# A change to a kernel

A Trainium2 kernel in raw Bass. Each change is traced through the code before it is run; then its result is given, and at the end why.

## The inputs

From the reference program:

~~~python
D_MODEL = 1024
BATCH = 1
SEQ = 512
DEPTH = 2
N_MIXERS = 2
ALPHA = (2 * DEPTH) ** 0.25
BETA = (8 * DEPTH) ** -0.25
LN_EPS = 1e-5
N_A = (DEPTH + 1) // 2
N_B = DEPTH // 2
D_FF = 2816
ML_HEADS = 4
ML_DQK = D_MODEL // (2 * ML_HEADS)
ML_DV = D_MODEL // ML_HEADS
ML_QK = ML_HEADS * ML_DQK
ML_PROJ = 2 * ML_QK + 2 * D_MODEL + 4 * ML_HEADS
CHUNK = 64
HEAD_DIM = 64
N_Q_HEADS = D_MODEL // HEAD_DIM
N_KV_HEADS = 4
GROUP = N_Q_HEADS // N_KV_HEADS
WINDOW = 128
BLOCK = 128
AT_PROJ = (N_Q_HEADS + 2 * N_KV_HEADS) * HEAD_DIM
MASK_VALUE = -1e30
HG_HEADS = 4
HG_DIM = 128
HG_WIDTH = HG_HEADS * HG_DIM
HG_CHUNK = 64
NSA_HEADS = 8
NSA_KV_HEADS = 2
NSA_GROUP = NSA_HEADS // NSA_KV_HEADS
NSA_DIM = 64
NSA_WIDTH = NSA_HEADS * NSA_DIM
NSA_KV_WIDTH = NSA_KV_HEADS * NSA_DIM
CMP_LEN = 32
CMP_STRIDE = 16
CMP_HIDDEN = 256
SLC_LEN = 64
SLC_TOP = 16
SLC_QBLOCK = 32
WINDOW_2 = 512
SWA_QBLOCK = 128
N_BRANCH = 3
MIX_WIDTH = HG_WIDTH + NSA_WIDTH
ROPE_THETA = 10000.0
def setup_inputs(seed=0):
    out = dict(first_inputs(seed))
    for name, value in second_inputs(seed + 1).items():
        if name != "x":
            out[name + "_2"] = value
    return out
def setup_inputs(seed=0):
    import zlib
    import numpy as np
    out = dict(_drawn_inputs(seed))
    spreads = {}
    factors = {'ml_norm_g': 8.0,
     'at_sink': 8.0,
     'hg_lb_logits_2': 8.0,
     'q_gain_2': 7.082,
     'k_gain_2': 7.718,
     'cmp_pe_k_2': 7.852}
    for name, (base, spread) in spreads.items():
        noise = np.random.default_rng([zlib.crc32(name.encode()), seed]).standard_normal(out[name].shape)
        drawn = base * np.exp(spread * noise) if base else spread * noise
        out[name] = __import__('jax').numpy.asarray(drawn.astype(out[name].dtype))
    for name, factor in factors.items():
        out[name] = (out[name] * factor).astype(out[name].dtype)
    return out
~~~

## The kernel

This version passes the check below. Parts that the changes do not touch are left out, as marked.

~~~python
from contextlib import ExitStack
import numpy as np
import concourse.bass as bass
from concourse import mybir
P = 128
T = 512
D = 1024
KD = D // P
FF = 2816
KF = FF // P
ALPHA = 4 ** 0.25
LN_EPS = 1e-5
# ... lines 13 to 21 left out
AX = mybir.AxisListType.X
F32 = mybir.dt.float32
# ... lines 24 to 31 stand in the diff
V_SINK = 16
V_LB = 32
# ... lines 34 to 71 left out
    at, spans = 0, {}
# ... lines 73 to 85 left out
    def up(self, name, *key, by=1):
        self.n[name] = self.n.get(name, 0) + by
        self.value[name, key] = self.n[name]
        return self.sem(name), by
    def also(self, name, *key):
        self.value[name, key] = self.n[name]
    def at(self, name, *key):
        return self.sem(name), self.value[name, key] if self.known else 1
# ... lines 94 to 104 left out
def along(ap, n):
    return ap[:, :, None].broadcast_to([ap.shape[0], ap.shape[1], n])
def blocks(ap, f=P):
    return ap.rearrange("p (i f) -> p i f", f=f)
# ... lines 109 to 117 left out
        self.up, self.at, self.also = self.tally.up, self.tally.at, self.tally.also
        sb = self.sb = lambda name, shape, dt=F32, scope=ctx: scope.enter_context(nc.sbuf_tensor(name, shape, dt))
        self.ps = ctx.enter_context(nc.psum_tensor("ps", [P, 8, 512], F32))
# ... lines 121 to 126 left out
        self.vc = sb("vc", [P, V_N])
        self.res = sb("res", [P, P])
        self.ident = self.res[:, :]
        self.tmps = sb("tmp", [P, 5, T])
        self.tmp = [self.tmps[:, i, :] for i in range(5)]
        self.z = [self.tmps[:, 2 * i:2 * i + 2, :].rearrange("p a n -> p (a n)") for i in range(2)]
        self.rows = sb("rows", [P, 2, D])
# ... lines 134 to 138 left out
    def bank(self, i):
        return self.ps[:, i, :]
# ... lines 141 to 221 left out
class Norm:
    def __init__(self, c, n, kind, by, first, row=None, then=None):
        self.c, self.n, self.kind, self.by, self.row, self.then = c, n, kind, by, row, then
# ... lines 225 to 229 left out
    def bank(self, h, i):
        return self.c.bank(self.banks[h] + i)
# ... lines 232 to 256 left out
        ins = t.matmul(b, xl[:, k, sl], wh, start=False, stop=k == self.k - 1)
# ... lines 258 to 354 left out
    def scale_v(self, v, i):
        c, n = self.c, self.n
        x, st = c.xr[:, i, :], c.st[:, i, :]
        H = lambda ap, h: ap[:, 4 * P * h:4 * P * h + 4 * P]
# ... lines 359 to 433 left out
        a.activation(c.tmp[4], x, SQUARE, accum_out=st[:, 2 * h:2 * h + 1]).then_inc(*c.up("nsq", n, h, i))
# ... lines 435 to 520 left out
        self.c, self.s, self.u0, self.before, self.hh, self.hl = c, s, u0, before, hh, hl
        self.nm = nm.start(u0 + 2 * KF, KF)
    def bank(self, j, i):
        return self.c.bank((2 * j + i) % 4 + (self.before.banks[1] if self.before and j < 2 else 0))
# ... lines 525 to 576 left out
        self.nm = nm.start(u0, KD)
# ... lines 578 to 588 left out
class Mlstm:
# ... lines 590 to 592 left out
        self.c, self.u0, self.before = c, u0, before
        def sb(name, shape):
            return c.sb("m" + name, shape, F32, scope)
        self.q, self.k = [sb(f"q{i}", [P, T]) for i in range(2)], [sb(f"k{i}", [P, T]) for i in range(2)]
        self.v = [sb(f"v{i}", [P, 4, 2 * P]) for i in range(2)]
        self.og, self.hs = sb("o", [P, 8, T]), sb("h", [P, 8, T])
        self.tb = sb("tb", [P, 4 * P])
        self.le, self.ge, self.one, self.mean256 = (self.tb[:, i * P:(i + 1) * P] for i in range(4))
        self.nM, self.nm, self.fx = (sb(f"r{i}", [64, T])[:, :] for i in range(3))
        self.att = sb("at", [P, 4 * 64])
# ... lines 603 to 616 left out
        def put(slot, chunk, *steps):
            chunk += 4 * slot
            place.setdefault(chunk, []).extend(steps)
# ... lines 620 to 653 left out
    def bank(p):
        return p if p < 4 else p % 2
# ... lines 656 to 661 left out
        up, at = c.up, c.at
# ... lines 663 to 724 left out
    def scalar(self, a_):
        c, a = self.c, a_
        up, at = c.up, c.at
        g, f, e1, e2 = c.tmp[0:4]
        for kind, *x in self.steps:
# ... lines 730 to 774 left out
            elif kind == "qk":
                n, i = x
                s, _, (lo, hi) = self.keys(n, i)
                w, bias = self.wt[i % 2], self.att[:, s * 64 + 32 * (n % 2) + n // 2:s * 64 + 32 * (n % 2) + n // 2 + 1]
# ... lines 779 to 812 left out
        up, at = c.up, c.at
# ... lines 814 to 904 left out
        up, at = c.up, c.at
# ... lines 906 to 924 left out
class Window:
    units = 12 + KD
    blocks = [(t, i) for t in range(8) for i in range(4)]
    def __init__(self, c, u0, before, scope):
        self.c, self.u0, self.before = c, u0, before
        def sb(name, shape):
            return c.sb("w" + name, shape, F32, scope)
        self.q, self.k, self.vt = sb("q", [P, 8, T]), sb("k", [P, 2, T]), sb("v", [P, 4, 2 * P])
# ... lines 933 to 942 left out
        up, at = c.up, c.at
        self.before.lead_t(t, self.u0, [c.bank(m) for m in range(4)])
# ... lines 945 to 992 left out
    def scalar(self, a):
        c = self.c
        up, at = c.up, c.at
# ... lines 996 to 1007 left out
        for m in range(n_units + 4):
# ... lines 1009 to 1020 left out
            if 0 <= m - 4:
                n = m - 4
                x, i = self.blocks[n]
                if i == 3:
                    a.wait_ge(*at("wpv", n))
                    a.activation(c.xh[:, x, :], c.bank(6 + x % 2), COPY).then_inc(*up("xh", "w", x))
            if 0 <= m - 3 < n_units:
# ... lines 1028 to 1033 left out
                a.activation(self.pt[n % 2][:, :, 0:w], c.ps[:, 4:6, 0:w], COPY).then_inc(*up("wpt", n))
    def vector(self, v):
        c = self.c
        up, at = c.up, c.at
        v.tensor_scalar(self.nsink[:, :], c.col(V_SINK, 16), -1.0, 1.0, MULT, MULT).then_inc(*up("wns"))
        for p in range(12):
            c.lo(v, self.u0 + p + AHEAD)
            if p in (5, 6):
                v.wait_ge(*at("wturn", "v", p - 5))
                v.tensor_copy(self.vt[:, :, (p - 5) * P:(p - 4) * P], blocks(c.bank(p - 1))).then_inc(*up("wvt", p - 5))
# ... lines 1044 to 1047 left out
        for m in range(n_units + 4):
            if m < n_units:
# ... lines 1050 to 1064 left out
                v.tensor_reduce(sm[:, 0:2], s[:, :, 0:w], AX, MAX, negate=True).then_inc(*up("wmax", n))
# ... lines 1066 to 1068 left out
                v.tensor_tensor(sm[:, 4:6], sm[:, 0:2], c.col(V_SINK + 2 * x, 2), ADD).then_inc(*up("wmax", n, "es"))
            if 0 <= m - 1 < n_units:
# ... lines 1071 to 1073 left out
                v.tensor_tensor(sm[:, 2:4], sm[:, 2:4], sm[:, 4:6], ADD).then_inc(*up("winv", n, "sum"))
                v.wait_ge(*at("winv", n, "sum"))
                v.reciprocal(sm[:, 2:4], sm[:, 2:4]).then_inc(*up("winv", n))
# ... lines 1077 to 1084 left out
        up, at = c.up, c.at
# ... lines 1086 to 1106 left out
class Nsa:
    slots = "KV ck Q H0 cv gt hq0 hf0 HIa hq1 hf1 H1 hq2 hf2 HIb hq3 hf3 HGa HGb".split()
    chunks = {"KV": 1, "Q": 16, "HIa": 8, "HIb": 8, "HGa": 8, "HGb": 8}
    count = {"KV": 4, "Q": 4, "H0": 4, "H1": 4, "HIa": 2, "HIb": 2, "HGa": 2, "HGb": 2}
    banks_of = {"KV": (0, 1, 2, 3), "ck": (4,), "Q": (6, 7, 0, 1), "H0": (5,), "cv": (4,), "gt": (5,), "hq0": (6,), "hf0": (0,),
                "HIa": (1, 0), "hq1": (1,), "hf1": (0,), "H1": (1,), "hq2": (0,), "hf2": (1,), "HIb": (0, 1), "hq3": (0,),
                "hf3": (1,), "HGa": (0, 1), "HGb": (0, 1)}
# ... lines 1114 to 1120 stand in the diff
        self.c, self.l, self.u0, self.before, self.after = c, l, u0, before, after
        early = ExitStack()
        def sb(name, shape, dt=F32, scope=scope):
            return c.sb(f"{name}{l}", shape, dt, scope)
        def ring(name, n, shape, scope=scope):
            return [c.sb(f"{name}{l}{i}", shape, F32, scope) for i in range(n)]
        self.q, self.k, self.v = sb("nq", [P, 4, T]), sb("nk", [P, 2, T]), sb("nv", [P, 4, 2 * P])
# ... lines 1128 to 1134 stand in the diff
        self.ss, self.lbs, self.hgain = sb("hss", [P, 16]), sb("hlb", [P, 32]), sb("hgn", [P, P])
        self.htb = sb("htb", [P, 6 * 32])
        self.pp, self.pt = ring("np", 2, [P, 2, T]), sb("nt", [P, 2, T])
        self.xxh, self.xxl = sb("nxh", [P, 16, 62], F32R), sb("nxl", [P, 16, 62], F32R)
        self.ch, self.hid, self.mats = sb("nch", [62, 2, 2 * P]), sb("nh", [P, 2, 2, 32]), sb("nm", [P, 2, 160])
        self.kct = sb("nkt", [64, P])
        self.pc, self.pct = sb("npc", [P, 4, 64]), sb("npt", [64, T])
# ... lines 1142 to 1153 left out
        self.slot = {name: p for p, name in enumerate(self.slots)}
# ... lines 1155 to 1160 left out
    def turned(self, name, i):
        return 5 if name == "KV" else self.banks_of[name][i]
    def use(self, kind, *a):
        l, x = self.l, lambda name, *k: ("n" + name, self.l, *k)
        if kind == "mm" and a[1] == 0:
            name = self.slots[a[0]]
            if name in ("KV", "Q"):
# ... lines 1168 to 1174 stand in the diff
            done = {"lv": x("lk", *a), "bp": x("bk", *a), "val": ("hsq", l, a[0]), "hz": ("xl", f"n{l}", 4 + a[0])}[kind]
            return [(self.ring[(kind, *a)], done)]
        if kind == "turn":
            return [(5, x("tok"))]
        if kind in ("cs", "ct", "cp"):
            return [(7, {"cs": x("cm", a[0], "mask"), "ct": x("cpt", a[0]), "cp": x("cc", a[0])}[kind])]
        if kind == "h1":
            return [(7, x("hid", a[0]))]
# ... lines 1183 to 1195 left out
    def order(self, chunks):
        place, at, end = {}, self.first, lambda name: self.first[name] + self.chunks.get(name, 4)
# ... lines 1198 to 1209 stand in the diff
        put(38, ("h2", 0))
        put(41, ("hTc",))
        put(end("H1") + 1, ("h1", 1))
        put(end("H1") + 2, ("h2", 1))
        put(end("gt") + 2, ("turn",))
        for h, s in enumerate(self.level_start):
# ... lines 1216 to 1224 left out
        for m in range(32):
# ... lines 1226 to 1229 left out
            if i == 3:
# ... lines 1231 to 1233 left out
                if n % 2:
                    put(s + 2 * m + 4, ("xa", n // 2), turn=1)
        for x, (a, b, d) in enumerate(self.compressed_at):
            put(a, ("cs", x))
            put(b, ("ct", x))
            put(d, ("cp", x))
            put(max(d + 1, s + 2 * (8 * x + 7) + 5), ("xb", x))
        out = []
# ... lines 1242 to 1252 stand in the diff
        s.wait_ge(*c.at(*after))
        s.dma_start(self.gain[:, :, :, :], c.gain[l, :, 0:512].rearrange("p (a b n) -> p a b n", a=2, b=4)).then_inc(*c.up("ngain", l, by=16))
# ... lines 1255 to 1269 left out
        for b, before in self.banks.get(("hz", h), ()):
# ... lines 1271 to 1284 left out
    def tensor(self, t):
        c, l = self.c, self.l
        up, at = c.up, c.at
        for step in self.steps:
            kind, *a = step
            waits = [before for b, before in self.banks.get(step, ()) if before and step != ("mm", 0, 0)]
            later = waits[1:] if kind == "mm" and len(self.banks_of[self.slots[a[0]]]) == 2 else []
# ... lines 1292 to 1294 left out
            if kind == "mm":
# ... lines 1296 to 1324 left out
                elif name[0] == "H":
                    if q == 0:
                        t.wait_ge(*at("nxx", l, int(name[1])))
# ... lines 1328 to 1337 left out
            elif kind == "hT":
                name, i = a
# ... lines 1340 to 1350 stand in the diff
            elif kind == "h2":
                ch, = a
                t.wait_ge(*at("nmats", l))
                t.wait_ge(*at("nhid", l, ch))
                w2 = self.mats[:, ch, 32:160].rearrange("p (h f) -> p h f", h=2)
                for i in range(2):
                    ins = t.matmul(c.bank(7)[0:64, 0:64], self.hid[:, i, :, :].rearrange("p g n -> p (g n)"), w2[:, i, :], start=i == 0, stop=i == 1)
                ins.then_inc(*up("nh2", l, ch))
            elif kind == "hTc":
                t.wait_ge(*at("nhn", l, "kc", "sum"))
                t.transpose(c.bank(7)[:, 0:64], self.kct[:, :], c.ident[0:64, 0:64]).then_inc(*up("nturn", l, "kc"))
            elif kind == "turn":
                t.wait_ge(*at("nev", l, self.slot["gt"]))
                for i in range(4):
                    ins = t.transpose(c.bank(5)[:, i * 32:(i + 1) * 32], self.ao[0:32, i * P:(i + 1) * P], c.ident[0:32, 0:32])
                ins.then_inc(*up("nturn", l, "gt"))
            elif kind == "lv":
# ... lines 1368 to 1374 stand in the diff
                k, q = self.kq[h % 2][:, 0:T], self.kq[h % 2][:, T:2 * T]
                if half >= 32:
# ... lines 1377 to 1385 left out
            elif kind == "bp":
# ... lines 1387 to 1389 left out
                Q = lambda j: self.kq[h % 2][:, T + j * P:T + (j + 1) * P]
# ... lines 1391 to 1394 left out
            elif kind == "val":
# ... lines 1396 to 1398 left out
                for i in range(2):
                    t.wait_ge(*at("nbk", l, h, i))
                    t.wait_ge(*at("nevd" if i else "nev", l, self.slot["HIa" if h < 2 else "HIb"], i))
# ... lines 1402 to 1409 left out
            elif kind == "S":
# ... lines 1411 to 1413 left out
                t.wait_ge(*at("nfm", l, "Q", i))
# ... lines 1415 to 1436 left out
            elif kind == "rt":
# ... lines 1438 to 1446 stand in the diff
                if x == 0:
# ... lines 1448 to 1457 left out
            elif kind == "cp":
                x, = a
                if x == 0:
                    t.wait_ge(*at("ncm", l, "vc"))
                t.wait_ge(*at("ncpt", l, x))
                t.matmul(c.bank(7), self.vcm[:, :], self.pct[:, :], start=True, stop=True).then_inc(*up("ncp", l, x))
    def scalar(self, a):
        c, l = self.c, self.l
        up, at = c.up, c.at
        eps = c.col(V_EPS + 1)
        a.wait_ge(*at("nlb", l, "d"))
        a.activation(self.lbs[:, 4:12], self.lbs[:, 4:12], EXP).then_inc(*up("nlbx", l))
        for step in self.steps:
# ... lines 1471 to 1477 left out
            elif kind == "evac":
# ... lines 1479 to 1483 left out
                if name[:2] in ("HI", "HG"):
                    half = 2 * P * (name[2] == "b")
                    a.wait_ge(*at("nhalf", l, p))
                    if name[:2] == "HI":
                        a.activation(self.hv[:, 0:2, half:half + 2 * P], blocks(b, 2 * P), COPY).then_inc(*up("nev", l, p, 0))
# ... lines 1489 to 1491 left out
                    for i in range(2):
                        if i:
                            a.wait_ge(*at("gemm", "unit", last))
                        a.activation(self.kq[h % 2][:, T * i:T * i + T], c.bank(self.banks_of[name][i]), SILU).then_inc(*up("nev", l, p, i))
                    continue
                a.wait_ge(*at("gemm", "unit", last))
                if name[0] == "h":
                    h = int(name[2])
# ... lines 1500 to 1528 stand in the diff
                dst = (self.k if name == "KV" else self.q)[:, 0:n, i * P:(i + 1) * P]
                a.wait_ge(*at("nhT", l, name, i))
                a.activation(dst, blocks(c.bank(self.turned(name, i))[:, 0:n * P]), COPY,
                             scale=1.0 if name == "KV" else 0.125).then_inc(*up("nfm", l, name, i))
            elif kind == "cmp":
                ch, = x
                a.wait_ge(*at("nxa", l, ch))
                if ch:
                    a.wait_ge(*at("gemm", "unit", self.unit["H0"] + 3))
                a.activation(self.xxh[:, :, :], self.xx, COPY).then_inc(*up("nxh", l, ch))
            elif kind == "h1":
                ch, = x
                a.wait_ge(*at("nturn", l, "H", ch))
                if ch:
                    a.wait_ge(*at("nh2", l, 0))
# ... lines 1544 to 1553 stand in the diff
                a.activation(s, s, SQRT, bias=eps[0:64, :], scale=1.0 / 64).then_inc(*up("hsd", l, "kc"))
            elif kind == "hTc":
                a.wait_ge(*at("nturn", l, "kc"))
                a.activation(self.kc2[:, :], c.bank(7)[:, 0:64], COPY).then_inc(*up("nkc2", l))
            elif kind == "bp":
                h, i = x
                a.wait_ge(*at("nlp", l, h, 8 + i))
                a.wait_ge(*(at("nval", l, h - 1) if h else at("nturn", l, "gt")))
                a.activation(self.ao[:, 384 * i:384 * i + 384], c.bank(self.ring[step])[:, 0:384], COPY).then_inc(*up("nbk", l, h, i))
            elif kind == "val":
# ... lines 1564 to 1566 left out
                if h == 0:
                    a.wait_ge(*at("nhn", l, "kc", "sum"))
                    a.wait_ge(*at("nhn", l, "Q", 3, "sum"))
                else:
                    a.wait_ge(*at("nss", l, h - 1))
                a.activation(self.ho[:, h, :], b, COPY).then_inc(*up("nvo", l, h))
                a.activation(c.tmp[4], b, SQUARE).then_inc(*up("hsq", l, h))
            elif kind == "hr":
# ... lines 1575 to 1577 left out
                a.activation(s, s, SQRT, bias=eps, scale=1.0 / P).then_inc(*up("hsd", l, lo))
            elif kind == "S":
# ... lines 1580 to 1584 left out
                a.wait_ge(*at("nmx", l, m))
                for g in range(2):
                    a.activation(p[:, g, 0:w], c.bank(2 + g)[:, 0:w], EXP, bias=self.top[:, n % 2, i, g:g + 1],
                                 accum_out=self.sums[:, n % 2, i, g:g + 1]).then_inc(*up("nex", l, m, g))
            elif kind == "T":
# ... lines 1590 to 1594 left out
                a.activation(self.pt[:, 0, 0:w], c.bank(2)[:, 0:w], COPY).then_inc(*up("npt0", l, m))
            elif kind == "cs":
                i, = x
                p = self.pc[:, :, :].rearrange("p i (g n) -> p (i g) n", g=2)[:, :, 0:31]
                a.wait_ge(*at("ncm", l, i, "less"))
                a.activation(p, p, EXP).then_inc(*up("ncx", l, i))
            elif kind == "ct":
# ... lines 1602 to 1605 left out
                a.activation(self.pct[:, :], c.bank(7)[0:64, :], COPY).then_inc(*up("ncpt", l, i))
            elif kind == "cp":
                i, = x
                a.wait_ge(*at("ncp", l, i))
                a.wait_ge(*(at("nxb", l, i - 1) if i else at("nhT", l, "Q", 3)))
                a.activation(c.tmp[2], c.bank(7), COPY).then_inc(*up("ncc", l, i))
            elif kind == "rt":
                n, = x
                a.wait_ge(*at("nrt", l, n))
                a.wait_ge(*(at("no", l, n - 1) if n else at("nhn", l, "Q", 3, "sum")))
                a.activation(c.tmp[3], c.bank(7), COPY).then_inc(*up("nrr", l, n))
            elif kind == "store":
                k, = x
                if k == 0:
                    a.wait_ge(*at("gemm", "unit", self.unit["HGb"] + 1))
                a.wait_ge(*(at("nxb", l, k) if k < 4 else at("nhz", l, k - 4)))
# ... lines 1622 to 1633 stand in the diff
        cs = [self.lbs[:, 4 * i:4 * i + 4] for i in range(8)]
        l0, l1 = c.col(V_LB, 4), c.col(V_LB + 4, 4)
        v.tensor_tensor(cs[0], l0, l1, MAX).then_inc(*up("nlb", l, "a"))
        v.wait_ge(*at("nlb", l, "a"))
        v.tensor_tensor(cs[1], l0, cs[0], SUB)
        v.tensor_tensor(cs[2], l1, cs[0], SUB).then_inc(*up("nlb", l, "d"))
        v.memset(self.hid[:, :, :, 31:32], 0.0)
# ... lines 1641 to 1643 left out
        for i in range(2):
            v.memset(self.ad[i][:, :], 0.0).then_inc(*up("nlb", l, "ad"))
        v.wait_ge(*at("nlbx", l))
        v.tensor_tensor(cs[3], cs[1], cs[2], ADD).then_inc(*up("nlb", l, "s"))
        v.wait_ge(*at("nlb", l, "s"))
        v.reciprocal(cs[3], cs[3]).then_inc(*up("nlb", l, "r"))
        v.wait_ge(*at("nlb", l, "r"))
        v.tensor_tensor(cs[4], cs[1], cs[3], MULT)
        v.tensor_tensor(cs[5], cs[2], cs[3], MULT).then_inc(*up("nlb", l, "p"))
        v.wait_ge(*at("nlb", l, "p"))
        v.tensor_tensor(cs[5], cs[4], cs[5], ADD).then_inc(*up("nlb", l, "c"))
# ... lines 1655 to 1661 stand in the diff
                u = self.unit_begins(*x)
                if u is not None:
# ... lines 1664 to 1669 stand in the diff
                f = self.decay[h % 2][:, 0:T]
                v.wait_ge(*at("nlb", l, "1-lb"))
                v.wait_ge(*at("nev", l, p))
                v.tensor_scalar(f, f, cs[7][:, h:h + 1], cs[6][:, h:h + 1], MULT, ADD).then_inc(*up("nhf", l, h, "f"))
# ... lines 1674 to 1685 stand in the diff
                ch, = x
                b = c.bank(7)
                if ch:
                    v.wait_ge(*at("nh2", l, 1))
                    for g in range(2):
                        r = slice(32 * g, 32 * g + 31)
# ... lines 1692 to 1698 stand in the diff
                v.tensor_scalar(n, b[0:64, 0:64], s, None, MULT).then_inc(*up("nhn", l, "kc", "n"))
                v.wait_ge(*at("nhn", l, "kc", "n"))
                v.tensor_tensor(o1, n, self.rc[:, 0, :], MULT)
                v.tensor_tensor(o2[:, 0:32], n[:, 32:64], self.rc[:, 1, 0:32], MULT)
                v.tensor_tensor(o2[:, 32:64], n[:, 0:32], self.rc[:, 1, 32:64], MULT).then_inc(*up("nhn", l, "kc", "rot"))
                v.wait_ge(*at("nhn", l, "kc", "rot"))
                for g in range(2):
                    r = slice(32 * g, 32 * g + 31)
                    ins = v.tensor_tensor(self.kct[r, 64 * g:64 * g + 64], o1[r, :], o2[r, :], ADD)
                ins.then_inc(*up("nhn", l, "kc", "sum"))
            elif kind == "lv":
                self.level(v, *x)
            elif kind == "val":
                h, = x
                v.wait_ge(*at("hsq", l, h))
                v.tensor_reduce(self.ss[:, 4 * h:4 * h + 4], blocks(c.tmp[4]), AX, ADD).then_inc(*up("nss", l, h))
            elif kind == "hr":
                lo, hi = x
                s = self.ss[:, 4 * lo:4 * hi]
                v.wait_ge(*at("hsd", l, lo))
                v.reciprocal(s, s).then_inc(*up("nho", l, lo, "inv"))
                v.wait_ge(*at("nho", l, lo, "inv"))
# ... lines 1721 to 1727 left out
            elif kind == "hy":
                h, = x
                p = self.slot["HGa" if h < 2 else "HGb"]
                o, sg = blocks(self.ho[:, h, :]), self.kq[h // 2][:, 0:2 * T].rearrange("p (i f) -> p i f", f=2 * P)
                v.wait_ge(*at("nho", l, h))
                for i in range(2):
                    v.wait_ge(*at("nev", l, p, i))
# ... lines 1735 to 1741 stand in the diff
                v.wait_ge(*at("nev", l, self.slot["ckcv"[2 * ch:2 * ch + 2]]))
                if ch:
                    v.wait_ge(*at("nxx", l, 0))
                for g in range(2):
                    r = slice(64 * g, 64 * g + 64)
                    src = self.cc[r, ch, :].rearrange("p (n c) -> p c n", c=16)
                    pos = self.mats[r, ch, 0:32]
# ... lines 1749 to 1752 left out
                ins.then_inc(*up("nxa", l, ch))
            elif kind == "cmp":
                ch, = x
                v.wait_ge(*at("nxh", l, ch))
                v.tensor_tensor(self.xxl[:, :, :], self.xx, f32(self.xxh[:, :, :]), SUB).then_inc(*up("nxx", l, ch))
            elif kind == "S":
# ... lines 1759 to 1764 left out
                v.tensor_tensor(b, b, over(self.diag, 2), ADD).then_inc(*up("nmk", l, m))
                v.wait_ge(*at("nmk", l, m))
                v.tensor_reduce(self.top[:, n % 2, i, :], c.ps[:, 2:4, 0:(i + 1) * P], AX, MAX, negate=True).then_inc(*up("nmx", l, m))
# ... lines 1768 to 1772 left out
                    v.wait_ge(*at("nPV", l, m - 1))
                v.tensor_copy(self.pt[:, 1, 0:w], c.bank(3)[:, 0:w]).then_inc(*up("npt1", l, m))
# ... lines 1775 to 1788 stand in the diff
                v.wait_ge(*at("nrr", l, n))
                if n >= 2:
                    v.wait_ge(*at("nta", l, n // 2 - 1))
                v.tensor_tensor(c.tmp[n % 2], c.bank(4), c.tmp[3], MULT).then_inc(*up("no", l, n))
            elif kind == "cs":
                self.compressed(v, *x)
            elif kind == "store":
# ... lines 1796 to 1805 left out
    def level(self, v, h, m):
        c, l = self.c, self.l
        up, at = c.up, c.at
        kq, half, d = self.kq[h % 2], self.halves[m], self.decay[h % 2]
# ... lines 1810 to 1822 left out
        if m == 7:
# ... lines 1824 to 1828 left out
            v.tensor_scalar(kq[:, T:T + P], kq[:, T + 3 * P:T + 4 * P], d[:, o + 2:o + 3], None, MULT).then_inc(*up("nbx", l, h))
# ... lines 1830 to 1839 left out
        else:
            for r in range(0, P, 2 * half):
                ins = v.tensor_copy(ad[r:r + half, :, r + half:r + 2 * half], blocks(b)[r:r + half, :, r + half:r + 2 * half])
            ins.then_inc(*up("nlk", l, h, m))
        if m == 5:
# ... lines 1845 to 1847 left out
            for r in range(0, P, 32):
                ins = v.tensor_copy(ad[r:r + 32, :, r:r + 32], near[r:r + 32, :, :])
# ... lines 1850 to 1863 stand in the diff
        else:
            four = lambda y: y
# ... lines 1866 to 1880 stand in the diff
        v.tensor_tensor(four(o2)[..., hi], four(xn)[..., lo], trig(1, hi), MULT).then_inc(*e("rot"))
        v.wait_ge(*at("nhn", l, name, i, "rot"))
        v.tensor_tensor(o1, o1, o2, ADD).then_inc(*e("sum"))
    def compressed(self, v, x):
        c, l = self.c, self.l
        up, at = c.up, c.at
        e = lambda what: (*up("ncm", l, x, what),)
        eight = lambda y: blocks(y, 32)[:, :, 0:31]
# ... lines 1889 to 1895 left out
        v.tensor_tensor(p3, eight(c.bank(7)[:, 0:2 * P]), eight(self.cneg), ADD).then_inc(*e("mask"))
        v.wait_ge(*at("ncm", l, x, "mask"))
        v.tensor_reduce(m, p3, AX, MAX, negate=True).then_inc(*e("max"))
        v.wait_ge(*at("ncm", l, x, "max"))
        v.tensor_tensor(p3, p3, along(m, 31), ADD).then_inc(*e("less"))
        v.wait_ge(*at("ncx", l, x))
        v.tensor_reduce(s, p3, AX, ADD).then_inc(*e("sum"))
        v.wait_ge(*at("ncm", l, x, "sum"))
        v.reciprocal(s, s).then_inc(*e("inv"))
        v.wait_ge(*at("ncm", l, x, "inv"))
        s2 = s.rearrange("p (i g) -> p i g", g=2)
        v.tensor_tensor(s2, s2, self.gt[:, :, 3 * x::12], MULT).then_inc(*e("gate"))
        v.wait_ge(*at("ncm", l, x, "gate"))
        v.tensor_tensor(p3, p3, along(s, 31), MULT).then_inc(*e("part"))
        v.wait_ge(*at("ncm", l, x, "part"))
        v.tensor_tensor(p3, p3, eight(self.cone), MULT).then_inc(*e("p"))
    def gpsimd(self, g):
        c, l = self.c, self.l
        up, at = c.up, c.at
        g.wait_ge(*at("ngain", l))
        for w in range(2):
            for i in range(4):
                g.tensor_tensor(self.rk[:, w, i, :, :], self.gain[:, w, 1:3, :], over(self.trig[:, w, i, :], 2), MULT)
            g.tensor_tensor(self.rc[:, w, :], self.gain[0:64, w, 3, :], self.ctrig[:, w, :], MULT)
# ... lines 1920 to 1926 stand in the diff
                g.tensor_tensor(self.q[:, i, :], c.tmp[0], c.tmp[1], ADD).then_inc(*up("nta", l, i))
            elif kind == "xb":
# ... lines 1929 to 1931 left out
                g.tensor_tensor(self.q[:, i, :], self.q[:, i, :], c.tmp[2], ADD).then_inc(*up("nxb", l, i))
def build(nc, xin, xtin, wst, vec, row, tab, mats_in, gain, out, plan):
    with ExitStack() as ctx:
# ... lines 1935 to 1938 left out
        u, n, ffns, nm, rows, tables, after = 0, 0, 0, None, {}, {}, None
        for step in plan:
            kind, args = step[0], step[1:]
            before = nm
            if kind[:3] == "ffn":
                if kind == "ffn_ln":
                    nm = Norm(c, n, "ln", 0.5 / ALPHA, 4, args[0], args[1] if len(args) > 1 else None)
                elif kind == "ffn_rms":
                    nm = Norm(c, n, "rms", 1.0, 4, args[0])
                else:
                    nm = Norm(c, n, None, 1.0, 4)
# ... lines 1950 to 1953 left out
            else:
                with ExitStack() as scope:
# ... lines 1956 to 1959 left out
                    else:
                        mixer, ver = Nsa(c, args[0], u, before, after, scope), f"n{args[0]}"
                tables[u + 3] = mixer, after
                stages.append(mixer)
                u += mixer.units - KD
# ... lines 1965 to 1971 stand in the diff
            start.tensor(t)
# ... lines 1973 to 1988 left out
        def sync_program(s):
# ... lines 1990 to 1997 left out
            for h in range(2):
                for i in range(4):
                    s.wait_ge(*c.at("copied", h, i))
                    sl = slice(i * P, i * P + P)
                    s.dma_start(outs[:, 4 * h:4 * h + 4, sl], blocks(c.stored(h, i))).then_inc(*c.up("stored", by=16))
            s.wait_ge(*c.at("stored"))
        nothing = Nothing()
# ... lines 2005 to 2043 left out
def stream(inp, plan):
# ... lines 2045 to 2049 left out
    for step in plan:
# ... lines 2051 to 2053 left out
        elif step[0] in ("ffn_rms", "ffn_end"):
# ... lines 2055 to 2070 left out
        elif step[0] == "nsa":
            l = step[1]
            w = inp["w_in_2"][l]
            gate = np.full(P, -1)
# ... lines 2075 to 2083 left out
            rows = np.concatenate([512 + order, np.arange(512)])
# ... lines 2085 to 2089 left out
    def put(at, a):
        a = np.asarray(a).reshape(-1, P)
        v[:, at:at + a.shape[0]] = a.T
    v[:, V_EPS] = LN_EPS / ALPHA ** 2
    v[:, V_EPS + 1] = RMS_EPS
    for q, at in enumerate((0, 64, 32, 96)):
# ... lines 2096 to 2129 left out
def kernel(**inputs):
# ... lines 2131 to 2137 left out
    args = [nc.dram_tensor(k, a.shape, _mybir.dt.float32, kind="ExternalInput").ap() for k, a in arrays.items()]
    args.append(nc.dram_tensor("out_0", [D, T], _mybir.dt.float32, kind="ExternalOutput").ap())
# ... lines 2140 to 2142 left out
~~~

## The check

Each version is built for the chip and then run in the instruction-level simulator with its race detector on. The run must end, and the outputs must be finite and agree with the reference within bounds. A version can fail by a data race, a semaphore race, a deadlock, NaN or inf, wrong values, a read of memory that it has not written, or a refusal by the build. The simulator fills memory that was never written with NaN and refuses most reads of bytes that still belong to an earlier tile.

## Change 1, to the kernel above

~~~diff
--- before.py
+++ after.py
@@ -24,8 +24,8 @@
 F32R = mybir.dt.float32r
 U32 = mybir.dt.uint32
 ADD, SUB, MULT, MAX, MIN = ALU.add, ALU.subtract, ALU.mult, ALU.max, ALU.min
-EXP, SQUARE, SQRT, COPY, IDENT, SILU, SIGM, LN, ABS = (
-    ACT.Exp, ACT.Square, ACT.Sqrt, ACT.Copy, ACT.Identity, ACT.Silu, ACT.Sigmoid, ACT.Ln, ACT.Abs)
+EXP, SQUARE, SQRT, COPY, IDENT, SILU, SIGM, LN, ABS, TANH = (
+    ACT.Exp, ACT.Square, ACT.Sqrt, ACT.Copy, ACT.Identity, ACT.Silu, ACT.Sigmoid, ACT.Ln, ACT.Abs, ACT.Tanh)
 V_EPS = 0
 V_GB = 4
 V_MNG = 8
@@ -1114,7 +1114,7 @@
     units = 35 + KD
     halves = (0, 1, 2, 4, 8, 16, 32, 64)
     decay_at = {1: 0, 2: 512, 4: 768, 8: 896, 16: 960, 32: 992, 64: 1008, 128: 1016}
-    level_start = (43, 59, 71, 87)
+    level_start = (43, 61, 73, 87)
     first_score = 32
     compressed_at = ((45, 47, 65), (60, 67, 69), (71, 73, 77), (85, 87, 91))
     def __init__(self, c, l, u0, before, after, scope):
@@ -1128,7 +1128,7 @@
         self.tb, self.kc2, self.vcm = sb("ntb", [P, 5 * P]), sb("nkc", [P, 64]), sb("nvc", [64, P])
         self.diag, self.cneg, self.cone = self.tb[:, 0:P], self.tb[:, P:3 * P], self.tb[:, 3 * P:]
         self.gt, self.st1 = sb("ng", [P, 4, 24]), sb("ns", [P, 64])
-        self.top, self.sums, self.rs = sb("nmx", [P, 2, 4, 2]), sb("nsu", [P, 2, 4, 2]), sb("nrs", [P, 2, 4, 2])
+        self.top, self.sums, self.rs = sb("nmx", [P, 2, 4, 2]), sb("nsu", [P, 2, 4, 2]), c.rows[:, 0, 0:T]
         self.kq, self.decay = ring("hkq", 2, [P, 2 * T + P]), ring("hd", 2, [P, 1024])
         self.hv, self.near = sb("hv", [P, 4, T]), sb("hn", [P, 4, 32])
         self.ad, self.ao = ring("had", 2, [P, T]), sb("hao", [P, 6 * P])
@@ -1168,7 +1168,7 @@
                 return [(b, x("hn", name, i, "n")) for i, b in enumerate(self.banks_of[name])]
             if len(self.banks_of[name]) == 2:
                 return [(b, x("evd" if i and name[:2] == "HI" else "ev", a[0], i)) for i, b in enumerate(self.banks_of[name])]
-            return [(self.banks_of[name][0], x("ev", a[0]))]
+            return [(self.banks_of[name][0], x("evd" if name[:2] in ("hq", "H0", "H1") else "ev", a[0]))]
         if kind == "hT":
             return [(self.turned(*a), x("fm", *a))]
         if kind in ("lv", "bp", "val", "hz"):
@@ -1198,12 +1198,16 @@
         def put(chunk, *steps, turn=5):
             place.setdefault(chunk, []).extend((turn, step) for step in steps)
         for i in range(4):
-            put(1 + 2 * i, ("hn", "KV", i))
-            put(4 + 2 * i, ("hT", "KV", i))
-            put(21 + 2 * i, ("hn", "Q", i))
-            put(25 + 3 * i, ("hT", "Q", i))
-        put(9, ("ca", 0))
-        put(11, ("cmp", 0))
+            put(1, ("hs", "KV", i))
+            put(2 + 2 * i, ("hn", "KV", i))
+            put(5 + 2 * i, ("hT", "KV", i))
+            put(21, ("hs", "Q", i))
+            put(22 + 2 * i, ("hn", "Q", i))
+            put(25 + 2 * i, ("hT", "Q", i))
+        put(1, ("hv", "KV"))
+        put(21, ("hv", "Q"))
+        put(10, ("ca", 0))
+        put(12, ("cmp", 0))
         put(34, ("ca", 1))
         put(40, ("cmp", 1))
         put(36, ("h1", 0))
@@ -1242,11 +1246,11 @@
         for p, name in enumerate(self.slots):
             for q in range(self.chunks.get(name, 4)):
                 out.append(("mm", p, q))
+                if q == self.chunks.get(name, 4) - 1 and name != "HGb":
+                    out.append(("evac", p))
                 out += [step for _, step in sorted(place.pop(at[name] + q, []), key=lambda x: x[0])]
-            if name != "HGb":
-                out.append(("evac", p))
         out += [step for k in sorted(place) for _, step in sorted(place[k], key=lambda x: x[0])] + [("hz", 0), ("hz", 1)]
-        out += [("store", k) for k in range(4)] + [("evac", self.slot["HGb"]), ("ahead",), ("hy", 2), ("hy", 3)]
+        out += [("evac", self.slot["HGb"])] + [("store", k) for k in range(4)] + [("ahead",), ("hy", 2), ("hy", 3)]
         return out + [("store", k) for k in range(4, KD)]
     def tables(self, s, after):
         c, l = self.c, self.l
@@ -1340,11 +1344,11 @@
                 b = c.bank(self.turned(name, i))
                 t.wait_ge(*at("nhn", l, name, i, "sum"))
                 for j in range(2 if name == "KV" else 4):
-                    ins = t.transpose(b[:, j * P:(j + 1) * P], c.tmp[2][:, j * P:(j + 1) * P], c.ident)
+                    ins = t.transpose(b[:, j * P:(j + 1) * P], self.rotated(i)[:, j * P:(j + 1) * P], c.ident)
                 ins.then_inc(*up("nhT", l, name, i))
             elif kind == "h1":
                 ch, = a
-                t.wait_ge(*at("nev", l, self.slot[f"H{ch}"]))
+                t.wait_ge(*at("nevd", l, self.slot[f"H{ch}"]))
                 for i in range(2):
                     ins = t.transpose(c.bank(7)[:, 64 * i:64 * i + 62], self.ch[:, ch, i * P:(i + 1) * P], c.ident[0:62, 0:62])
                 ins.then_inc(*up("nturn", l, "H", ch))
@@ -1368,7 +1372,7 @@
                 h, m = a
                 half, b = self.halves[m], c.bank(self.ring[step])
                 if m == 0:
-                    t.wait_ge(*at("nev", l, self.slot[f"hq{h}"]))
+                    t.wait_ge(*at("nevd", l, self.slot[f"hq{h}"]))
                     t.wait_ge(*at("nhf", l, h, "k"))
                 else:
                     t.wait_ge(*at("nup", l, h, m - 1))
@@ -1438,9 +1442,7 @@
                 n, = a
                 t.wait_ge(*at("nrs", l, n))
                 for i in range(4):
-                    for g in range(2):
-                        ins = t.matmul(c.bank(7)[64 * g:64 * g + 64, i * P:(i + 1) * P],
-                                       self.rs[:, n % 2, i, g:g + 1].broadcast_to([P, 64]), c.ident, start=True, stop=True)
+                    ins = t.transpose(c.bank(7)[:, i * P:(i + 1) * P], self.rs[:, i * P:(i + 1) * P], c.ident)
                 ins.then_inc(*up("nrt", l, n))
             elif kind == "cs":
                 x, = a
@@ -1500,29 +1502,35 @@
                     if h >= 2:
                         a.wait_ge(*(at("nlp", l, h - 2, 9) if name[1] == "q" else at("nbx", l, h - 2)))
                     if name[1] == "q":
-                        ins = a.activation(self.kq[h % 2][:, T:2 * T], b, SILU)
+                        ins = a.activation(self.kq[h % 2][:, T:2 * T], b, TANH, scale=0.5)
                     else:
-                        ins = a.activation(self.decay[h % 2][:, 0:T], b, SIGM)
+                        ins = a.activation(self.decay[h % 2][:, 0:T], b, TANH, scale=0.5)
                 elif name[0] == "c":
                     ins = a.activation(self.cc[:, "kv".index(name[1]), :], b, COPY)
                 elif name[0] == "H":
-                    ins = a.activation(self.ch[:, int(name[1]), :], b[0:62, 0:2 * P], SILU)
+                    ins = a.activation(self.ch[:, int(name[1]), :], b[0:62, 0:2 * P], TANH, scale=0.5)
                 else:
-                    ins = a.activation(self.ao[0:32, 0:T], b[0:32, :], SIGM)
+                    ins = a.activation(self.ao[0:32, 0:T], b[0:32, :], TANH, scale=0.5)
                 ins.then_inc(*up("nev", l, p))
-            elif kind == "hn":
+            elif kind == "hs":
                 name, i = x
                 n = 2 * P if name == "KV" else T
                 b = c.bank(self.banks_of[name][i])
                 a.wait_ge(*at("gemm", "unit", self.unit[name] + 3))
+                if i >= 2:
+                    a.wait_ge(*at("nhn", l, name, i - 2, "sq"))
+                elif name == "Q":
+                    a.wait_ge(*at("nhT", l, "KV", 3))
+                a.activation(c.tmp[(0, 4)[i % 2]][:, 0:n], b[:, 0:n], SQUARE).then_inc(*up("nsq", l, name, i))
+            elif kind == "hv":
+                name, = x
+                s = self.stat(name)
+                a.wait_ge(*at("nhn", l, name, 3, "sq"))
+                a.activation(s, s, SQRT, bias=eps, scale=1.0 / 64).then_inc(*up("hsd", l, name))
                 if name == "KV":
-                    a.activation(self.v[:, i, :], b[:, 2 * P:T], COPY).then_inc(*up("nvt", l, i))
-                if (name, i) >= ("KV", 2) or name == "Q":
-                    a.wait_ge(*at("nhn", l, *self.chain(name, i, 2), "sq"))
-                a.activation(c.tmp[(0, 4)[i % 2]][:, 0:n], b[:, 0:n], SQUARE).then_inc(*up("nsq", l, name, i))
-                a.wait_ge(*at("nhn", l, name, i, "sq"))
-                s = self.stat(i)[:, 0:n // 64]
-                a.activation(s, s, SQRT, bias=eps, scale=1.0 / 64).then_inc(*up("hsd", l, name, i))
+                    for i in range(4):
+                        ins = a.activation(self.v[:, i, :], c.bank(self.banks_of[name][i])[:, 2 * P:T], COPY)
+                    ins.then_inc(*up("nvt", l))
             elif kind == "hT":
                 name, i = x
                 n = 2 if name == "KV" else 4
@@ -1544,10 +1552,10 @@
                 else:
                     a.wait_ge(*at("nlb", l, "ad"))
                 for g in range(2):
-                    ins = a.activation(self.hid[:, :, g, 0:31], c.bank(7)[:, 0:P].rearrange("p (h f) -> p h f", h=2)[:, :, 31 * g:31 * g + 31], COPY)
+                    ins = a.activation(self.hid[:, :, g, 0:31], c.bank(7)[:, 0:P].rearrange("p (h f) -> p h f", h=2)[:, :, 31 * g:31 * g + 31], COPY, scale=0.5)
                 ins.then_inc(*up("nhid", l, ch))
             elif kind == "h2" and x[0] == 0:
-                s = self.stat(0)[0:64, 8:9]
+                s = self.st1[0:64, 56:57]
                 a.wait_ge(*at("nh2", l, 0))
                 a.activation(self.pct[:, 0:64], c.bank(7)[0:64, 0:64], SQUARE, accum_out=s).then_inc(*up("nsq", l, "kc"))
                 a.wait_ge(*at("nsq", l, "kc"))
@@ -1622,12 +1630,8 @@
                 a.activation(c.xh[:, k, :], self.result(k), COPY).then_inc(*up("xh", f"n{l}", k))
     def result(self, k):
         return self.q[:, k, :] if k < 4 else self.c.bank(self.ring["hz", k - 4])
-    def stat(self, i):
-        return self.st1[:, 16 * (i % 2):16 * (i % 2) + 16]
-    @staticmethod
-    def chain(name, i, back):
-        n = (0 if name == "KV" else 4) + i - back
-        return ("KV", n) if n < 4 else ("Q", n - 4)
+    def stat(self, name):
+        return self.st1[:, 0:16] if name == "KV" else self.st1[:, 0:32]
     def vector(self, v):
         c, l = self.c, self.l
         up, at = c.up, c.at
@@ -1655,7 +1659,9 @@
         v.wait_ge(*at("nlb", l, "c"))
         v.tensor_tensor(cs[6], cs[4 + l], cs[4], SUB).then_inc(*up("nlb", l, "lb"))
         v.wait_ge(*at("nlb", l, "lb"))
-        v.tensor_scalar(cs[7], cs[6], -1.0, 1.0, MULT, ADD).then_inc(*up("nlb", l, "1-lb"))
+        v.tensor_scalar(cs[7], cs[6], -0.5, 0.5, MULT, ADD).then_inc(*up("nlb", l, "less"))
+        v.wait_ge(*at("nlb", l, "less"))
+        v.tensor_scalar(cs[6], cs[6], 0.5, 0.5, MULT, ADD).then_inc(*up("nlb", l, "1-lb"))
         for step in self.steps:
             kind, *x = step
             if kind == "mm":
@@ -1664,6 +1670,13 @@
                     c.lo(v, u + AHEAD)
             elif kind == "ahead":
                 c.lo(v, self.unit["HGb"] + 4)
+            elif kind == "evac" and self.slots[x[0]][:2] in ("hq", "H0", "H1"):
+                p, = x
+                name = self.slots[p]
+                b = c.bank(self.banks_of[name][0])
+                o, b = (self.kq[int(name[2]) % 2][:, T:2 * T], b) if name[0] == "h" else (self.ch[:, int(name[1]), :], b[0:62, 0:2 * P])
+                v.wait_ge(*at("nev", l, p))
+                v.scalar_tensor_tensor(out=o, in0=o, scalar=1.0, in1=b, op0=ADD, op1=MULT).then_inc(*up("nevd", l, p))
             elif kind == "evac" and self.slots[x[0]][:2] == "hf":
                 p, = x
                 h = int(self.slots[p][2])
@@ -1674,12 +1687,22 @@
                 v.wait_ge(*at("nhf", l, h, "f"))
                 if h >= 2:
                     v.wait_ge(*at("nlp", l, h - 2, 9))
-                v.tensor_scalar(self.kq[h % 2][:, 0:T], f, -1.0, 1.0, MULT, ADD).then_inc(*up("nhf", l, h, "k"))
+                v.tensor_scalar(self.kq[h % 2][:, 0:T], f, -0.5, 0.5, MULT, ADD).then_inc(*up("nhf", l, h, "k"))
             elif kind == "evac" and self.slots[x[0]][:2] == "HI":
                 p, = x
                 half = 2 * P * (self.slots[p][2] == "b")
                 v.wait_ge(*at("gemm", "unit", self.unit[self.slots[p]] + 1))
                 v.tensor_copy(self.hv[:, 2:4, half:half + 2 * P], blocks(c.bank(self.banks_of[self.slots[p]][1]), 2 * P)).then_inc(*up("nevd", l, p, 1))
+            elif kind == "hs":
+                name, i = x
+                n = 4 if name == "KV" else 8
+                v.wait_ge(*at("nsq", l, name, i))
+                v.tensor_reduce(self.st1[:, n * i:n * i + n], c.tmp[(0, 4)[i % 2]][:, 0:64 * n].rearrange("p (h d) -> p h d", d=64), AX,
+                                ADD).then_inc(*up("nhn", l, name, i, "sq"))
+            elif kind == "hv":
+                name, = x
+                v.wait_ge(*at("hsd", l, name))
+                v.reciprocal(self.stat(name), self.stat(name)).then_inc(*up("nhn", l, name, "inv"))
             elif kind == "hn":
                 self.head_norm(v, *x)
             elif kind == "h2":
@@ -1692,7 +1715,7 @@
                         ins = v.tensor_copy(self.vcm[r, 64 * g:64 * g + 64], b[r, 0:64])
                     ins.then_inc(*up("ncm", l, "vc"))
                     continue
-                s, n, o1, o2 = self.stat(0)[0:64, 8:9], self.pct[:, 64:128], self.pct[:, 128:192], self.pct[:, 192:256]
+                s, n, o1, o2 = self.st1[0:64, 56:57], self.pct[:, 64:128], self.pct[:, 128:192], self.pct[:, 192:256]
                 v.wait_ge(*at("hsd", l, "kc"))
                 v.reciprocal(s, s).then_inc(*up("nhn", l, "kc", "inv"))
                 v.wait_ge(*at("nhn", l, "kc", "inv"))
@@ -1735,7 +1758,7 @@
                 v.tensor_tensor(o, o, sg[:, :, h % 2 * P:h % 2 * P + P], MULT).then_inc(*up("nhy", l, h))
             elif kind == "turn":
                 v.wait_ge(*at("nturn", l, "gt"))
-                v.tensor_copy(self.gt[:, :, :], c.bank(5)[:, 0:P].rearrange("p (i f) -> p i f", f=32)[:, :, 0:24]).then_inc(*up("ntok", l))
+                v.tensor_scalar(self.gt[:, :, :], c.bank(5)[:, 0:P].rearrange("p (i f) -> p i f", f=32)[:, :, 0:24], 0.5, 0.5, MULT, ADD).then_inc(*up("ntok", l))
             elif kind == "ca":
                 ch, = x
                 v.wait_ge(*at("nmats", l))
@@ -1775,14 +1798,14 @@
             elif kind == "rs":
                 n, = x
                 gate = 3 * (n // 2) + 1 + n % 2
-                r = self.rs[:, n % 2, :, :]
+                r = self.sums[:, n % 2, :, :]
                 for g in range(2):
                     v.wait_ge(*at("nex", l, 4 * n + 3, g))
                 if n == 0:
                     v.wait_ge(*at("ntok", l))
-                v.reciprocal(r, self.sums[:, n % 2, :, :]).then_inc(*up("nrs", l, n, "inv"))
-                v.wait_ge(*at("nrs", l, n, "inv"))
-                v.tensor_tensor(r, r, self.gt[:, :, gate::12], MULT).then_inc(*up("nrs", l, n))
+                v.reciprocal(r, r).then_inc(*up("ninv", l, n, "inv"))
+                v.wait_ge(*at("ninv", l, n, "inv"))
+                v.tensor_tensor(r, r, self.gt[:, :, gate::12], MULT).then_inc(*up("ninv", l, n))
             elif kind == "o":
                 n, = x
                 v.wait_ge(*at("nPV", l, 4 * n + 3))
@@ -1850,14 +1873,16 @@
             ins.then_inc(*up("nlk", l, h, "near"))
         if half < 64:
             self.decays(v, h, 2 * half)
+    def rotated(self, i):
+        return self.c.tmp[(2, 0)[i % 2]]
     def head_norm(self, v, name, i):
         c, l = self.c, self.l
         up, at = c.up, c.at
         e = lambda what: (*up("nhn", l, name, i, what),)
         n = 4 if name == "KV" else 8
         heads = lambda y: y[:, 0:64 * n].rearrange("p (h d) -> p h d", d=64)
-        b, s = heads(c.bank(self.banks_of[name][i])), self.stat(i)[:, 0:n]
-        sq, xn, o1, o2 = heads(c.tmp[(0, 4)[i % 2]]), heads(c.tmp[1]), heads(c.tmp[2]), heads(c.tmp[3])
+        b, s = heads(c.bank(self.banks_of[name][i])), self.st1[:, n * i:n * i + n]
+        xn, o1, o2 = heads(c.tmp[1]), heads(self.rotated(i)), heads(c.tmp[3])
         if name == "KV":
             four = lambda y: y.rearrange("p (b g) d -> p b g d", b=2)
             trig = lambda w, d: self.rk[:, w, i, :, d][:, :, None, :].broadcast_to([P, 2, 2, len(range(64)[d])])
@@ -1866,15 +1891,14 @@
             trig = lambda w, d: over(self.rq[:, w, i, d], 8)
         if name == "KV" and i == 0:
             v.wait_ge(*at("nrope", l))
-        v.wait_ge(*at("nsq", l, name, i))
-        v.tensor_reduce(s, sq, AX, ADD).then_inc(*e("sq"))
-        v.wait_ge(*at("hsd", l, name, i))
-        v.reciprocal(s, s).then_inc(*e("inv"))
-        v.wait_ge(*at("nhn", l, name, i, "inv"))
+        if i == 0:
+            v.wait_ge(*at("nhn", l, name, "inv"))
         v.tensor_tensor(xn, b, along(s, 64), MULT).then_inc(*e("n"))
         v.wait_ge(*at("nhn", l, name, i, "n"))
-        if (name, i) != ("KV", 0):
-            v.wait_ge(*at("nhT", l, *self.chain(name, i, 1)))
+        if i >= 2:
+            v.wait_ge(*at("nhT", l, name, i - 2))
+        elif i:
+            v.wait_ge(*at("nhn", l, name, 3, "sq"))
         lo, hi = slice(0, 32), slice(32, 64)
         v.tensor_tensor(four(o1), four(xn), trig(0, slice(0, 64)), MULT)
         v.tensor_tensor(four(o2)[..., lo], four(xn)[..., hi], trig(1, lo), MULT)
@@ -1920,7 +1944,12 @@
             ins = g.tensor_tensor(self.rq[:, w, :, :], over(self.gain[:, w, 0, :], 4), self.trig[:, w, :, :], MULT)
         ins.then_inc(*up("nrope", l))
         for kind, *x in self.steps:
-            if kind == "xa":
+            if kind == "rs":
+                n, = x
+                g.wait_ge(*at("ninv", l, n))
+                g.wait_ge(*(at("nrt", l, n - 1) if n else at("nxx", l, 1)))
+                g.tensor_copy(blocks(self.rs, 64), along(self.sums[:, n % 2, :, :].rearrange("p i g -> p (i g)"), 64)).then_inc(*up("nrs", l, n))
+            elif kind == "xa":
                 i, = x
                 g.wait_ge(*at("no", l, 2 * i + 1))
                 g.wait_ge(*at("ncs", l, i))
@@ -1965,7 +1994,7 @@
                 nm = Norm(c, n, "rms", 1.0, 0, args[1]) if kind == "nsa" else Norm(c, n, "ln", 1.0 / ALPHA, 0, args[0])
                 stages.append(OutProj(c, u, ver, nm, mixer))
                 u += KD
-            rows[u - 3] = nm, ("nxx", args[0], 1) if kind == "nsa" else None
+            rows[u - 3] = nm, ("nrt", args[0], 7) if kind == "nsa" else None
             n += 1
         assert u == c.n_units, (u, c.n_units)
         def tensor_program(t):
~~~

### Trace

1. Hunks in order.
- `TANH` is added. `level_start` becomes (43, 61, 73, 87).
- `self.rs` becomes `c.rows[:, 0, 0:T]`.
- In `use`, the release of hq/H0/H1 banks becomes `nevd`.
- `order`: the steps `hs`, `hv`, `hn`, `hT` are placed anew, and `ca` 0 and `cmp` 0 move one chunk later. `evac` moves ahead of the other steps of its chunk, and HGb's evac ahead of the first stores.
- Tensor: `hT` reads `rotated(i)`, `h1` and `lv` wait for `nevd`, and `rt` becomes four transposes.
- Scalar: tanh evacuations, the squares in `hs`, and one SQRT plus the v copies in `hv`. `hid` is scaled by 0.5, and the kc statistic moves to `st1[0:64, 56:57]`.
- Vector: `lbs` constants, a multiply for hq/H, k halved, reductions in `hs`, reciprocal in `hv`, gate affine, `ninv`, and `head_norm` rebuilt.
- GpSimd: `rs` is a copy into rows. The row load now waits for `nrt` 7.

2. Tanh algebra. Does q keep its value? `(t + 1) * x` with t = tanh(x/2) is 2·silu(x), so q is doubled. k becomes `-0.5 * f + 0.5`, which is half of 1 - f. The product q·k is unchanged.
The decay should be lb + (1-lb)(0.5 + 0.5t) = (0.5 + 0.5lb) + (0.5 - 0.5lb)t. `cs[7]` is formed from the old `cs[6]`, then `less` is waited for, then `cs[6]` is overwritten. This matches `cs[7]`, `cs[6]` in the `f` line.
H is doubled in `ch`, and `scale=0.5` in the `hid` copy restores it. The gates get 0.5t + 0.5 in `ntok`. The values agree.

3. Operands of the new multiply. `in0=o` is SBUF and `in1=b` is PSUM, so only one tensor input comes from PSUM. The vector engine waits for `nev, l, p` before reading what scalar wrote. The bank's next user waits for `("nevd", l, p)`, the key that `up("nevd", l, p)` makes. The `lv` and `h1` readers moved too.

4. `rs` bytes. GpSimd writes column i·128 + 64g + c with the `sums` entry of (i, g), by then the reciprocal times the gate. The transpose of block i gives `bank(7)[64g + c, i*P + token]`, the layout the removed matmuls made. Before trip n = 0 GpSimd waits for `nxx` 1, the last subtract that reads `self.xx`. For n = 1..7 it waits for `nrt` n-1.
The row DMA waits for `nrt` 7, so it cannot overwrite `rs`. Could that wait block the weights? rt 7 follows score m = 31 near chunk 32 + 62 + 3 = 97, and needs weights only up to HGb. The row is keyed at a unit inside the output projection, after those. No cycle shows in the printed lines.

5. `sums` reuse. The scalar wait before overwriting `sums` for n + 2 stands in lines left out. A wait on `("nrs", l, n)` would now mean GpSimd's copy, which is later than the vector reads. Whether it uses another key cannot be read.

6. `nvt`: the key changes from `("nvt", l, i)` to `("nvt", l)`, and no hunk changes a wait on it. No printed line waits for `nvt`. Either nobody waits for it, or an unseen wait has lost its key. The printed text does not decide that.

7. Temporaries. KV squares alternate tmp 0 and 4, and `hs` i waits for the reduction of i-2. `hn` 1 writes tmp 0 as `rotated(1)` only after `sq` 3, so squares 0 and 2 are consumed. `hn` 2 writes tmp 2 after `nhT` 0, and `hn` 3 writes tmp 0 after `nhT` 1. Q's first square waits for `nhT, KV, 3`, and through `nsq` the vector side inherits it. `cp` writes tmp 2 only after `nhT` Q 3 for i = 0. `st1[:, 0:16]` is last read by `hn` KV 3, whose `"n"` the vector engine waits for before Q's reductions. These close.

8. Who reads the KV banks now? Before the change, for each i, scalar did `a.activation(self.v[:, i, :], b[:, 2 * P:T], COPY)` and then the SQUARE, whose `nsq` the vector chain waited for. The release `("nhn", l, "KV", i, "n")` therefore stood behind the v copy.
After the change scalar does SQUARE on banks 0, 1, 2, 3, then waits for `sq` 3. It then issues `a.activation(s, s, SQRT, ...).then_inc(*c.up("hsd", l, name))` in effect, and only after that the four v copies of banks 0..3, ending in `nvt`.
The vector engine in `hv` waits for `hsd`, takes the reciprocal, and `hn` KV 0 waits only for `inv` (and `nrope`). It then reads `heads(c.bank(0))`. None of this waits for `nvt`.

9. First consequence, trip i = 0. After `hsd` scalar reads bank 0 columns 256..511 on all 128 partitions. After `hsd` and a 16-column reciprocal, the vector engine reads bank 0 columns 0..255 on all partitions. The two share bank and quadrants with nothing between them. The Trainium skill's PSUM page says two different engines on one bank × quadrant collide even when both read and the columns are disjoint. A ScalarE instruction there costs some hundreds of ns, so overlap at bank 0 is likely as well as permitted. The same pair is unordered for i = 1.

10. Second consequence. Does the next writer of banks 0 and 1 wait for the copies? `banks_of["Q"]` is (6, 7, 0, 1). `use` for KV still returns `x("hn", name, i, "n")`. So `mm` of Q, chunk 0, waits for `nhn` KV 0 and 1 `"n"`, and then Q's matmuls may write banks 0 and 1. Those increments descend from `hsd`, which fires before the copies.
Could the weight split order it? The unit's `c.lo` is issued `AHEAD` units earlier, so for Q's first unit it precedes or stands level with ck's start, before `hv` in step order. `hT` KV 0 is at chunk 5, behind that `mm`, and its wait is on a vector sum anyway. The first printed scalar increment after the copies that the tensor engine depends on is `nfm` KV 0, for a later transpose into bank 5. Nothing printed orders the v copies of banks 0 and 1 before Q's matmuls, though in time the copies would normally be done.

11. Remaining places. `kc` uses `st1` column 56, clear of columns 0..31. Q has no v copy: scalar reads its banks before `hsd` and again only after `nhT`, so `hn` is clean there. For HGb the evac precedes the stores while `hz` stands before it. Its waits are partly unseen.

12. Weighing. The tanh rewriting and the `rs` move hold together. The exposed place is `hv` for KV: the v copies follow the signal that lets the vector engine read the same banks and, through `"n"`, lets the tensor engine overwrite banks 0 and 1. It is met early, at the KV normalisation. The forecast is a data race on PSUM. The remaining doubt is whether the detector counts the read pair, and whether left-out scalar or tensor lines carry an ordering. A lost `nvt` key refusing the build is the second candidate.

Verdict before the run: it fails with a data race (chance of passing: 32 in 100).

### Result

The version failed with a data race.

~~~text
PsumBankConflict: PSUM bank conflict (core 0): DVE READ(ps) and the earlier Activation READ(ps) both use PSUM bank 0, partitions 0-31, and nothing orders them: the earlier instruction is Activation instruction #904 and engine DVE is only synchronized with Activation instructions through #903.
Prior Instruction I-27673 : ACT Activation out=[dt.float32@nv0_set:[[1024, 128], [1, 256]]] in=[dt.float32@ps_set+256:[[4096, 128], [1, 256]], 0, 1, 0] func=ActivationFunctionType.Copy 
Current Instruction I-22800 : DVE TensorTensor wait:S[s_nhn]>=5 out=[dt.float32@tmp_set+512:[[2560, 128], [1, 256]]] in=[dt.float32@ps_set:[[4096, 128], [1, 256]], dt.float32@ns0_set:[[64, 128], [1, 4], [0, 64]]] op=AluOpType.mult  update:S[s_nhn]++1
~~~

## Trying a fix

Steps 8 and 9 found this fault. Activation #904 is the `nv0` copy from `ps` column 256, the first instruction after the SQRT that raises `hsd`; DVE's `tmp` multiply of bank 0 by `ns0` is ordered only through #903. Copying before that SQRT also closes step 10.

~~~diff
--- before.py
+++ after.py
@@ -1526,10 +1526,10 @@
                 name, = x
                 s = self.stat(name)
-                a.wait_ge(*at("nhn", l, name, 3, "sq"))
-                a.activation(s, s, SQRT, bias=eps, scale=1.0 / 64).then_inc(*up("hsd", l, name))
                 if name == "KV":
                     for i in range(4):
                         ins = a.activation(self.v[:, i, :], c.bank(self.banks_of[name][i])[:, 2 * P:T], COPY)
                     ins.then_inc(*up("nvt", l))
+                a.wait_ge(*at("nhn", l, name, 3, "sq"))
+                a.activation(s, s, SQRT, bias=eps, scale=1.0 / 64).then_inc(*up("hsd", l, name))
             elif kind == "hT":
                 name, i = x
~~~

The four copies precede the SQRT on the scalar queue, so `hsd` now covers them for all four banks, and through `inv` and `"n"` the Q matmuls in banks 0 and 1 follow too. The copies need only the KV matmuls, for which `hs` already waited, and no count or space changes. The remaining risk is a later fault that this early one hid, in the `rs` rows, the `sums` reuse or the HGb order. Chance of passing: 82 in 100.

The patched version passed the check.

The run confirms that the copies ahead of the SQRT end the conflict; the patched version was not run on a chip. This cures the fault, since `hsd` now covers all four copies and, through `"n"`, the release of banks 0 and 1; no run tested that release alone. It gives up the overlap of the v copies with the reciprocal and the head norms. The printed lines show no further place to mend.

## Why change 1 failed

The deciding rule is in the message, and the Trainium skill's PSUM page agrees: ScalarE and VectorE reads of one bank × quadrant collide even at disjoint columns, with an error and mostly wrong data. Before the change, each v copy stood ahead of that block's SQUARE and SQRT on the scalar queue. A chip would be harmed where the reads overlap (not run).

The trace in hindsight. The forecast was right. Steps 8 and 9 decided it, and they hold for bank 0. For i = 2 and 3 the pair is ordered: at Q's first `mm` the vector engine's `c.lo` waits for a `whi` that scalar raises after all four v copies, and `hn` KV 2 and 3 come later. Step 12's doubt whether the detector counts two reads is settled: it does. Step 6's changed `nvt` key did not stop the build, since the simulator ran. Step 10 named a second hazard, Q's matmuls released on `"n"` for banks 0 and 1; the message does not report it, and the patched version orders it through `hsd`. Steps 5 and 6 rested on left-out waits, as did step 10's remark on `c.lo` and step 4's placing of `rt` 7. The `sums` and `rs` lines stand unchanged in the patched version, which passed.

To carry over. When a PSUM read is moved behind a semaphore increment on its engine, list every other engine that the increment lets onto that bank in the same quadrants, readers at disjoint columns included. Check too that the bank's release to the next matmul still comes after the moved read.
